# A change to a kernel

A Trainium2 kernel in raw Bass. Each change is traced through the code before it is run; then its result is given, and at the end why.

## The inputs

From the reference program:

~~~python
D_MODEL = 1024
BATCH = 1
SEQ = 512
DEPTH = 1
D_MIX = D_MODEL
CONV_CH = D_MIX // 2
CONV_WIDTH = 31
FOX_HEADS = 8
FOX_HEAD_DIM = 64
FOX_WIDTH = FOX_HEADS * FOX_HEAD_DIM
Q_BLOCK = 128
N_MEM = 256
MEM_HEADS = 4
MEM_HEAD_DIM = 128
MEM_INNER = MEM_HEADS * MEM_HEAD_DIM
D_FF = 4 * D_MODEL
EPS = 1e-6
NEG_INF = -1e30
IN_COLS = 2 * CONV_CH + 3 * FOX_WIDTH + FOX_HEADS
DEPTH_2 = 2
N_MIXERS = 2
N_MLA_LAYERS = (DEPTH_2 + 1) // N_MIXERS
N_HYENA_LAYERS = DEPTH_2 // N_MIXERS
MLA_HEADS = 8
QK_NOPE_DIM = 128
QK_ROPE_DIM = 64
V_HEAD_DIM = 128
Q_LORA_RANK = 384
KV_LORA_RANK = 256
MLA_IN_DIM = Q_LORA_RANK + KV_LORA_RANK + QK_ROPE_DIM
ROPE_THETA = 10000.0
HYENA_ORDER = 2
HYENA_EMB_DIM = 33
HYENA_FILTER_WIDTH = 64
HYENA_FAST_DECAY = 0.3
HYENA_SLOW_DECAY = 1.5
HYENA_TARGET = 1e-2
SHORT_CONV_WIDTH = 3
D_FF_2 = 2816
FFN_CONV_WIDTH = 3
NORM_EPS = 1e-5
RMS_EPS = 1e-6
DEEPNORM_ALPHA = (2.0 * DEPTH_2) ** 0.25
DEEPNORM_BETA = (8.0 * DEPTH_2) ** -0.25
def setup_inputs(seed=0):
    out = dict(first_inputs(seed))
    for name, value in second_inputs(seed + 1).items():
        if name != "x":
            out[name + "_2"] = value
    return out
def setup_inputs(seed=0):
    import zlib
    import numpy as np
    out = dict(_drawn_inputs(seed))
    spreads = {}
    factors = {'mla_g_q_2': 8.0,
     'mla_g_kv_2': 8.0,
     'hy_freq_2': 4.566,
     'hy_d_bias_2': 4.884,
     'ln1_b_2': 2.675}
    for name, (base, spread) in spreads.items():
        noise = np.random.default_rng([zlib.crc32(name.encode()), seed]).standard_normal(out[name].shape)
        drawn = base * np.exp(spread * noise) if base else spread * noise
        out[name] = __import__('jax').numpy.asarray(drawn.astype(out[name].dtype))
    for name, factor in factors.items():
        out[name] = (out[name] * factor).astype(out[name].dtype)
    return out
~~~

## The kernel

This version passes the check below. Parts that the changes do not touch are left out, as marked.

~~~python
from contextlib import ExitStack
import numpy as np
import concourse.bass as bass
from concourse import mybir
F = mybir.dt.float32
R = mybir.dt.float32r
I32 = mybir.dt.int32
ALU = mybir.AluOpType
ACT = mybir.ActivationFunctionType
AX = mybir.AxisListType.X
S = 512
D = 1024
# ... lines 13 to 22 left out
MLA_SCALE = float(192.0 ** -0.5)
# ... lines 24 to 37 left out
CHUNKS = [
    ("dft_cs", 0, 2048), ("dft_kx", 0, 256), *[("win_ag", i, 2048) for i in range(4)], *[("win_v", i, 2048) for i in range(2)],
    *[("win_qk", i, 2048) for i in range(4)], *[("w_mk", i, 2048) for i in range(2)],
    *[("w_out", i, 2048) for i in range(4)],
# ... lines 42 to 51 stand in the diff
for _o in range(2):
    CHUNKS += [("dft_z", 0, 2048), ("dft_i", 0, 2048)]
CHUNKS += [("hy_o", i, 2048) for i in range(4)]
CHUNKS += [("up2_1", i, 2048) for i in range(22)] + [("down2_1", i, 2048) for i in range(11)]
CH = {}
# ... lines 57 to 62 left out
    def then_inc(self, sem, n):
        return self
QUIET = Quiet()
class Values:
# ... lines 67 to 70 left out
    def up(self, sem, *names, by=1):
        n = self.count[id(sem)] = self.count.get(id(sem), 0) + by
        for name in names:
            self.value[name] = (sem, n)
        return sem, by
    def now(self, sem):
        return sem, self.count.get(id(sem), 0)
    def at(self, *name):
        if not self.final:
            return None, 0
        return self.value[name]
class Lane:
    def __init__(self, eng):
        self.eng, self.passed = eng, {}
    def wait_ge(self, sem, value):
        if self.eng is None or self.passed.get(id(sem), 0) >= value:
            return
        self.eng.wait_ge(sem, value)
        self.passed[id(sem)] = value
    def mm(self, out, lhs, rhs, start, stop, shared=False):
        if self.eng is None:
            return QUIET
        if shared:
            return self.eng.matmul(out, lhs, rhs, start=start, stop=stop, skip_group_check=True)
        return self.eng.matmul(out, lhs, rhs, start=start, stop=stop)
    def mm3(self, out, lh, ll, rh, rl, start, stop, shared=False):
        self.mm(out, ll, rh, start, False, shared)
        self.mm(out, lh, rl, False, False, shared)
        return self.mm(out, lh, rh, False, stop, shared)
    def turn(self, out, src, ident):
        return QUIET if self.eng is None else self.eng.transpose(out, src, ident)
    def act(self, out, src, fn, scale=1.0, bias=0.0, total=None):
        if self.eng is None:
            return QUIET
        if total is not None:
            return self.eng.activation(out, src, fn, bias=bias, scale=scale, accum_out=total)
        if fn == ACT.Copy:
            return self.eng.activation(out, src, fn, scale=scale)
        return self.eng.activation(out, src, fn, scale=scale, bias=bias)
    def copy(self, out, src, scale=1.0):
        return self.act(out, src, ACT.Copy, scale)
    def tt(self, out, a, b, op):
        return QUIET if self.eng is None else self.eng.tensor_tensor(out, a, b, op)
    def ts(self, out, a, s1, s2, o1, o2=None):
        if self.eng is None:
            return QUIET
        if s2 is None:
            return self.eng.tensor_scalar(out, a, s1, None, o1)
        return self.eng.tensor_scalar(out, a, s1, s2, o1, o2)
# ... lines 120 to 123 left out
    def low(self, out, src, high):
        return self.tt(out, src, high.bitcast(F), ALU.subtract)
    def recip(self, out, src):
        return QUIET if self.eng is None else self.eng.reciprocal(out, src)
    def rmax(self, out, src):
        return QUIET if self.eng is None else self.eng.reduce_max(out, src, AX)
# ... lines 130 to 137 left out
        self.n, self.order, self.slot, self.before = n, [], {}, {}
    def add(self, *name):
        k = len(self.order)
        self.slot[name] = k % self.n
        self.before[name] = self.order[k - self.n] if k >= self.n else None
        self.order.append(name)
def temporaries():
    ring = Ring(4)
# ... lines 146 to 159 left out
    for n in range(32):
        ring.add("up", n)
    for n in range(8):
        ring.add("y3", n)
    for n in range(5):
# ... lines 165 to 177 stand in the diff
                ring.add("fu", d // 2, n)
        if d == 2:
            for n in range(24):
                ring.add("hy", n)
# ... lines 182 to 194 left out
def build(nc, t):
    es = ExitStack()
    BASE = 16512
    def sb(name, kb, shape, dt=F):
        return nc.alloc_sbuf_tensor_at(name, shape, dt, offset=BASE + int(kb * 1024))
    def sem(name):
        return es.enter_context(nc.semaphore(name))
    with es:
        psum = [es.enter_context(nc.psum_tensor(f"ps{i}", [128, 512], F)) for i in range(8)]
        acc, act_tile, dve_tile, pool_tile = sem("acc"), sem("act_tile"), sem("dve_tile"), sem("pool_tile")
        w_high, w_low, w_low2 = sem("w_high"), sem("w_low"), sem("w_low2")
        w_land = [sem(f"w_land{i}") for i in range(2)]
        kd_stored = [sem(f"kd_stored{i}") for i in range(16)]
        kb_land = [sem("kb_land0"), sem("kb_land1")]
# ... lines 209 to 215 stand in the diff
        V = Values()
        up, at, now = V.up, V.at, V.now
        ring = temporaries()
# ... lines 219 to 223 left out
        PAR = sb("PAR", 72, [128, NPC])
        IDT = sb("IDT", 75, [128, 128])
# ... lines 226 to 231 stand in the diff
        A = 90
        FW = sb("FW", A, [64, 4096])
# ... lines 234 to 287 left out
        Y2 = sb("Y2", A + 32, [128, 8, 512])
        Y3 = sb("Y3", A + 32, [128, 8, 512])
# ... lines 290 to 296 stand in the diff
        CVL = sb("CVL", A + 48, [128, 2, 512], R)
        KRH = sb("KRH", A + 52, [128, 512], R)
        KRL = sb("KRL", A + 54, [128, 512], R)
        CS = sb("CS", A + 56, [128, 512])
        SN = sb("SN", A + 58, [128, 512])
        POSI = sb("POSI", A + 88, [128, 512], I32)
        ANG = sb("ANG", A + 90, [128, 512])
        AN2 = sb("AN2", A + 92, [128, 512])
# ... lines 305 to 312 stand in the diff
        V2L = sb("V2L", A + 84, [128, 4, 256], R)
        PA = sb("PA", A + 88, [128, 4, 512])
        PAH = sb("PAH", A + 96, [128, 4, 512], R)
        PAL = sb("PAL", A + 104, [128, 4, 512], R)
        QRS = sb("QRS", A + 112, [128, 512])
        PADB = [sb(f"PAD{i}", A + 76 + 2.25 * i, [128, 514]) for i in range(4)]
        VG = [sb(f"VG{i}", A + 32 + 16 * i, [128, 8, 512]) for i in range(3)]
# ... lines 320 to 325 left out
        KB = [sb(f"KB{i}", 8 * i, [128, 2048]) for i in range(2)]
# ... lines 327 to 333 left out
        def bank(*group):
            return psum[bank_of[group]]
        def tmp(*name):
            return TMP[ring.slot[name]]
        def blk(i):
            return slice(128 * i, 128 * i + 128)
# ... lines 340 to 350 left out
        def tensor_program(pe):
            turn, held, tenant, begun = [0], set(), [None] * 8, set()
            def open_bank(*group, hold=False):
                while turn[0] % 8 in held:
                    turn[0] += 1
                i = turn[0] % 8
                turn[0] += 1
                if hold:
                    held.add(i)
                if tenant[i] is not None:
                    pe.wait_ge(*at("free", *tenant[i]))
                tenant[i] = group
                bank_of[group] = i
                return psum[i]
# ... lines 365 to 379 left out
            def column_sum(parts, nb=4):
                for group, ap, need, freed, done in parts:
                    ps = bank(*group) if group in begun else open_bank(*group, hold=True)
                    pe.wait_ge(*at(*need))
# ... lines 384 to 387 left out
                    if freed and done:
                        ins.then_inc(*up(acc, ("tf", *freed), done))
                    elif freed:
                        ins.then_inc(*up(acc, ("tf", *freed)))
                    elif done:
                        ins.then_inc(*up(acc, done))
                    if done:
                        close(*group)
            def spread(*group, slot, nb=4):
                ps = open_bank(*group)
                pe.wait_ge(*at("col", *group))
                for b in range(nb):
                    ins = pe.mm(ps[:, blk(b)], SM[:, slot + b:slot + b + 1].to_broadcast([128, 128]), IDT[:],
                                b == 0, b == nb - 1, shared=True)
                ins.then_inc(*up(acc, group))
            def total(*group, ap, need):
# ... lines 404 to 410 stand in the diff
                    return pe.mm3(ps[:], wh[:, col:col + 128], wl[:, col:col + 128], *operand(k), k == 0, k == KT - 1)
                for c, n in enumerate(chunks):
                    wh, wl = chunk(n)
                    if c == 0 and head:
                        ps = [open_bank(group, base + m, hold=True) for m in range(MT)]
                        for k in range(KT):
                            for m in range(MT):
                                ins = step(ps[m], m, k, wh, wl)
                                if k == KT - 1:
                                    ins.then_inc(*up(acc, (group, base + m), *[("w_used", n)] * (m == MT - 1)))
# ... lines 421 to 423 left out
                            if between and k < KT - 1:
                                between(k)
                    else:
                        for m in range(MT):
                            g = base + c * MT + m
# ... lines 429 to 434 stand in the diff
            def feat(k):
                return HH[:, k, :], HL[:, k, :]
            for l in range(3):
                ps = open_bank("mlp", l)
# ... lines 439 to 445 left out
                pe.mm(ps[0:64, :], lhs, rhs, True, True).then_inc(*up(acc, ("mlp", l)))
            def make_h(sgn, o, c, rb):
                for q in (rb, 2 + rb):
# ... lines 449 to 452 left out
                    pe.mm3(ps[:], H3H[:, blk(q)], H3L[:, blk(q)], WPH[:, w:w + 512], WPL[:, w:w + 512],
                           True, True).then_inc(*up(acc, ("h", sgn, o, q, c)))
            def spectrum(n, o, kind, part, nm, between=None):
                wh, wl = chunk(n)
                for c in range(2):
                    for m in range(nm):
                        ps = open_bank("sp", o, kind, m, c)
                        for kt in range(2):
                            col = kt * 128 * nm + 128 * m + 1024 * part
# ... lines 462 to 511 left out
            for c, n in enumerate(CH["win_v"]):
                wh, wl = chunk(n)
# ... lines 514 to 522 left out
            def qk_tile(n):
                if n >= 8:
                    return
                wh, wl = chunk(CH["win_qk"][n // 2])
# ... lines 527 to 612 left out
            for c, n in enumerate(CH["w_mv"]):
                wh, wl = chunk(n)
# ... lines 615 to 623 left out
            def mem_q(n):
                w = CH["w_mq"][n // 2]
                wh, wl = chunk(w)
                ps = open_bank("mq", n)
                for k in range(8):
                    col = (2 * k + n % 2) * 128
# ... lines 630 to 673 left out
            def down(group, chunks, after):
                ps = [open_bank(group, m) for m in range(8)]
                def step(m, k, kk, wh, wl):
                    col = kk * 1024 + 128 * m
# ... lines 678 to 680 left out
                for c, n in enumerate(chunks[:-1]):
                    wh, wl = chunk(n)
                    for kk in range(2):
# ... lines 684 to 686 left out
                        ins.then_inc(*up(acc, (group, "used", k), *[("w_used", n)] * kk))
                wh, wl = chunk(chunks[-1])
                for m in range(8):
                    for kk in range(2):
                        ins = step(m, 2 * len(chunks) - 2 + kk, kk, wh, wl)
                    ins.then_inc(*up(acc, (group, m), *[("w_used", chunks[-1])] * (m == 7)))
                    if after:
# ... lines 694 to 721 stand in the diff
                    ps = open_bank("kn", p, m)
                    for k in range(2):
                        col = k * 512 + m * 128
                        pe.wait_ge(*at("cvn", k))
                        ins = pe.mm3(ps[:], wh[:, col:col + 128], wl[:, col:col + 128], CVH[:, k, :], CVL[:, k, :],
                                     k == 0, k == 1)
                    ins.then_inc(*up(acc, ("kn", p, m)))
            def mla_v(p):
# ... lines 730 to 753 stand in the diff
                    for i in range(4):
                        pe.wait_ge(*at("lp", h, i))
                        ins = pe.turn(ps[:, blk(i)], PA[:, i, blk(j)], IDT[:])
                    ins.then_inc(*up(acc, ("lt", h, j)))
            def mla_pv(h):
# ... lines 759 to 769 stand in the diff
            for p in range(4):
                mla_t(2 * p)
                mla_s(2 * p + 1)
                mla_pv(2 * p)
# ... lines 774 to 779 stand in the diff
                mla_pv(2 * p + 1)
# ... lines 781 to 812 left out
            for o in range(2):
                n = CH["dft_z"][o]
                wh, wl = chunk(n)
                for m in range(4):
                    for part in range(2):
                        odd = 2 * (part ^ (m // 2))
                        for c in range(2):
                            ps = open_bank("zf", o, m, part, c)
                            for kt in range(2):
                                col = kt * 1024 + 256 * m + 128 * part
# ... lines 823 to 829 left out
                wh, wl = chunk(n)
                def istep(m, k):
                    part, mf = k % 2, k // 2
                    h = part ^ (mf // 2)
                    col = 256 * (4 * part + mf)
# ... lines 835 to 854 left out
        def scalar_program(act):
            done = [0]
            def weights(n):
                while done[0] <= min(n, len(CHUNKS) - 1):
                    i = done[0]
                    done[0] += 1
                    cols, s = CHUNKS[i][2], i % 2
                    act.wait_ge(*at("w_land", i))
                    if i >= 2:
                        act.wait_ge(*at("w_used", i - 2))
                    act.copy(WH[s][:, 0:cols], W32[s][:, 0:cols]).then_inc(*up(w_high, ("w_high", i)))
            def out(*names):
                return up(act_tile, *names)
            def high(dst, src, name, scale=1.0):
                act.copy(dst, src, scale).then_inc(*out((*name, "hi")))
# ... lines 870 to 952 left out
            def root(sums, slot, eps, nb=4):
                act.wait_ge(*at(*sums))
                act.act(SM[:, slot:slot + nb], bank(*sums)[:, 0:nb], ACT.Sqrt, 1.0, par(eps)).then_inc(
                    *out(("root", *sums), ("free", *sums)))
# ... lines 957 to 1122 left out
            def mem_exp(h):
                for i in range(4):
                    need = [("mt", h - 1, 1)] if h else []
# ... lines 1126 to 1180 left out
            act.act(SN[:], ANG[:], ACT.Sin).then_inc(*out(("sine",)))
            act.act(AN2[:], ANG[:], ACT.Abs).then_inc(*out())
            act.wait_ge(*now(act_tile))
            act.act(CS[:], AN2[:], ACT.Sin, -1.0, par("halfpi")).then_inc(*out(("cosine",)))
            roots_next()
            def q_high(n):
                act.wait_ge(*at("nqt", n))
# ... lines 1188 to 1246 stand in the diff
                    if h:
                        act.wait_ge(*at("lo", h - 1))
                    high(PAH[:, j, :], bank("lt", h, j)[:], ("lpt", h, j))
# ... lines 1250 to 1257 stand in the diff
                mla_turned(2 * p)
# ... lines 1259 to 1266 stand in the diff
                mla_out(2 * p + 1)
                if p < 3:
                    mla_v(p + 1)
            def deep(d, n):
                for k in {3: (0,), 4: (1, 2), 5: (3, 4), 6: (5, 6), 7: (7,)}.get(n, ()):
                    act.wait_ge(*at("cx", d, k))
                    act.wait_ge(*at("tf", *ring.before["dc", d, k]))
                    act.act(tmp("dc", d, k)[:], X[:, k, :], ACT.Square, ROOT_D).then_inc(*out(("dcq", d, k)))
            def deep_norm(d, ahead, split=True):
                g, b = (("ln1_g0", "ln1_b0"), ("ln2_g0", "ln2_b0"), ("ln1_g1", "ln1_b1"), ("ln2_g1", "ln2_b1"))[d]
                act.wait_ge(*at("var", d))
                act.act(SM[:, 24:28], SM[:, 24:28], ACT.Sqrt, 1.0, par("eps5")).then_inc(*out(("sd", d)))
                for k in range(8):
# ... lines 1280 to 1282 left out
                    act.act(X[:, k, :], X[:, k, :], ACT.Identity, par(g, k), par(b, k)).then_inc(
# ... lines 1284 to 1365 left out
        def vector_program(dve):
            taps = [0]
            def out(*names):
                return up(dve_tile, *names)
            def weights(n):
                cols, s = CHUNKS[n][2], n % 2
                h = cols // 2
                dve.wait_ge(*at("w_high", n))
                dve.low(WL[s][:, h:cols], W32[s][:, h:cols], WH[s][:, h:cols]).then_inc(*up(w_low2, ("w_low2", n)))
            def low(dst, src, hi, name, *names):
                dve.wait_ge(*at(*name, "hi"))
                dve.low(dst, src, hi).then_inc(*out(name, *names))
            def vacant(*name):
                if ring.before[name] is not None:
                    dve.wait_ge(*at("tf", *ring.before[name]))
# ... lines 1381 to 1546 left out
            def maximum(group, nk, scale, slot):
                i = group[2]
                mx = SM[:, slot + i:slot + i + 1]
                dve.wait_ge(*at(*group))
                dve.rmax(mx, bank(*group)[:, 0:nk]).then_inc(*out())
                dve.wait_ge(*now(dve_tile))
                dve.ts(mx, mx, scale, -1.0, ALU.mult, ALU.mult).then_inc(*out(("max", *group)))
                dve.wait_ge(*at("exp", *group))
                dve.recip(SM[:, slot + 8 + i:slot + 9 + i], SM[:, slot + 4 + i:slot + 5 + i]).then_inc(
                    *out(("rcp", *group)))
# ... lines 1557 to 1651 left out
            def mem_soft(h):
                slot = 32 * (h % 2) + 160
# ... lines 1654 to 1679 left out
            for n in range(32):
# ... lines 1681 to 1685 left out
                dve.wait_ge(*now(dve_tile))
# ... lines 1687 to 1693 left out
            dve.wait_ge(*at("pos"))
            dve.cast(ANG[:], POSI[:]).then_inc(*out())
            dve.wait_ge(*now(dve_tile))
            dve.ts(ANG[:], ANG[:], par("inv"), None, ALU.mult).then_inc(*out())
            reduce_angle(ANG[:], 128, ("angle",))
            dve.wait_ge(*at("sine"))
            dve.ts(SN[:], SN[:], par("sgn"), None, ALU.mult).then_inc(*out(("tab",)))
            def normed(name, group, k, src, g, hi, lo, ready, last):
                dve.wait_ge(*at(group))
                vacant(name, k)
# ... lines 1704 to 1773 stand in the diff
            def deep(d, group, n):
# ... lines 1775 to 1782 left out
            def deep_norm(d, split=True):
                mu, va, sq = SM[:, 12:16], SM[:, 24:28], SM[:, 28:32]
                dve.wait_ge(*at("ds", d))
                dve.ts(mu, bank("ds", d)[:, 0:4], 1.0 / D, None, ALU.mult).then_inc(*out(("col", "mu", d), ("free", "ds", d)))
                dve.wait_ge(*now(dve_tile))
                dve.tt(sq, mu, mu, ALU.mult).then_inc(*out())
                dve.wait_ge(*now(dve_tile))
# ... lines 1790 to 1792 left out
                dve.recip(SM[:, 20:24], va).then_inc(*out(("col", "rstd", d)))
                for k in range(9):
                    if k < 8:
# ... lines 1796 to 1798 left out
                        dve.wait_ge(*now(dve_tile))
# ... lines 1800 to 1857 left out
            for o in range(2):
                for m in range(4):
                    for c in range(2):
                        kr = KB[m % 2][:, half(c)]
# ... lines 1862 to 1918 left out
            def weights(n):
                while done[0] <= min(n, len(CHUNKS) - 1):
                    i = done[0]
                    done[0] += 1
                    cols, s = CHUNKS[i][2] // (2 if i in SHARED else 1), i % 2
                    pool.wait_ge(*at("w_high", i))
                    step = 512 if i in PIECES else cols
                    for q in range(0, cols, step):
                        p = slice(q, q + step)
                        ins = pool.low(WL[s][:, p], W32[s][:, p], WH[s][:, p])
                    ins.then_inc(*up(w_low, ("w_low", i)))
            def out(*names):
                return up(pool_tile, *names)
# ... lines 1932 to 2096 left out
        def sync_program(sp):
            def load(name, dst, src):
                sp.dma(dst, src).then_inc(*up(land[name], (name,), by=16))
            def weights(*chunks):
                for n in chunks:
                    name, i, cols = CHUNKS[n]
                    if n >= 2:
                        sp.wait_ge(*at("w_high", n - 2))
                        sp.wait_ge(*at("w_low", n - 2))
                        if n - 2 in SHARED:
                            sp.wait_ge(*at("w_low2", n - 2))
                    sp.dma(W32[n % 2][:, 0:cols], t[name][i]).then_inc(*up(w_land[n % 2], ("w_land", n), by=16))
# ... lines 2109 to 2156 left out
            for q, (dst, src, row) in enumerate([(QA, CHI, 0), (QA, CLO, 1), (KA, NHI, 2), (KA, NLO, 3)]):
                for g in range(2):
                    sp.dma(dst[row:row + 97:32, g, :].bitcast(F), src[4 * g:4 * g + 4, :].bitcast(F)).then_inc(
                        *up(land[f"aug{q}{g}"], ("aug", q, g), by=16))
# ... lines 2161 to 2174 stand in the diff
                if o:
                    sp.wait_ge(*at("kbu", 0, 0))
# ... lines 2177 to 2183 stand in the diff
                    elif o:
                        sp.wait_ge(*at("kbu", 0, m + 2))
                    else:
                        sp.wait_ge(*at("xs"))
                    for k in range(36):
                        sp.wait_ge(*at("kd", k))
# ... lines 2190 to 2200 stand in the diff
            for k in range(8):
                sp.wait_ge(*at(f"out{k}"))
# ... lines 2203 to 2222 left out
def layout(v):
    f32 = np.float32
    o = {}
    def cut(w, kt, mt):
        K, M = w.shape
        n = M // (128 * mt)
        return np.ascontiguousarray(w.reshape(kt, 128, n, mt * 128).transpose(2, 1, 0, 3).reshape(n, 128, -1))
# ... lines 2230 to 2243 left out
    o["w_mq"] = cut(v["w_mq"][0], 8, 2)
    o["w_mo"] = cut(v["w_mo"][0], 4, 4)
    o["w_up"] = cut(v["w_up"][0], 8, 2)
# ... lines 2247 to 2261 stand in the diff
    o["mla_o"] = cut(v["mla_w_o_2"][0], 8, 2)
    o["hy_in"] = cut(v["hy_w_in_2"][0], 8, 2)
    o["hy_o"] = cut(v["hy_w_o_2"][0], 8, 2)
    for l in range(2):
        up = v["ffn_w_up_2"][l]
# ... lines 2267 to 2298 left out
    fs = np.zeros((64, 256), f32)
# ... lines 2300 to 2305 left out
    def feat(x):
        return np.ascontiguousarray(x.T.reshape(8, 128, -1).transpose(1, 0, 2))
    o["xt"] = feat(v["x"][0])
    o["memt"] = feat(v["mem"][0])
# ... lines 2310 to 2316 stand in the diff
        p[:, POFF[name]:POFF[name] + c.shape[1]] = c
    for n, k in (("g_mix_pre", "norm_mix_pre"), ("g_mix_post", "norm_mix_post"), ("g_mem_pre", "norm_mem_pre"),
# ... lines 2319 to 2354 left out
~~~

## The check

Each version is built for the chip and then run in the instruction-level simulator with its race detector on. The run must end, and the outputs must be finite and agree with the reference within bounds. A version can fail by a data race, a semaphore race, a deadlock, NaN or inf, wrong values, a read of memory that it has not written, or a refusal by the build. The simulator fills memory that was never written with NaN and refuses most reads of bytes that still belong to an earlier tile. The race detector takes semaphore waits and drains, with what follows from them, as order. Queue order serves between TensorE's matmuls and transposes, except in the row-tile case below; on another engine it does not order a compute instruction's write after an earlier compute instruction's read, whatever the distance. It also counts as data races, when nothing orders them, two engines on one PSUM bank and 32-partition quadrant, reads included; two matmuls from different row tiles of one tiling mode into one bank and quadrant; and two Pool instructions in which different Q7 cores both read or both write the same 16 partitions, the cores being counted from each operand's start partition. A wait on an engine's compute instruction covers its earlier compute instructions. Most reads of SBUF or PSUM bytes last written under another tensor's name are refused, padding included.

## Change 1, to the kernel above

~~~diff
--- before.py
+++ after.py
@@ -42,10 +42,10 @@
     *[("w_mv", i, 2048) for i in range(2)],
     *[("w_mq", i, 2048) for i in range(2)], *[("w_mo", i, 2048) for i in range(2)],
     *[("w_up", i, 2048) for i in range(16)], *[("w_down", i, 2048) for i in range(16)],
-    *[("mla_in", i, 2048) for i in range(3)], ("mla_inx", 0, 1024),
+    *[("mla_in", i, 2048) for i in range(3)],
 ]
 for _p in range(4):
-    CHUNKS += [("uq", _p, 1536), ("ukv", _p, 1024)]
+    CHUNKS += [("uq", _p, 1152), ("ukv", _p, 1024)]
 CHUNKS += [("mla_o", i, 2048) for i in range(4)]
 CHUNKS += [("up2_0", i, 2048) for i in range(22)] + [("down2_0", i, 2048) for i in range(11)]
 CHUNKS += [("hy_in", i, 2048) for i in range(12)]
@@ -165,13 +165,10 @@
         ring.add("cq", n)
     for k in range(3):
         ring.add("nq", k)
-    ring.add("rk", 0)
-    ring.add("rk", 1)
     for k in range(2):
         ring.add("nv", k)
     for p in range(4):
-        ring.add("rq", p, 0)
-        ring.add("rq", p, 1)
+        ring.add("rq", p)
     for d in range(4):
         if d in (1, 3):
             for n in range(44):
@@ -209,7 +206,7 @@
         kx_land = sem("kx_land")
         land = {}
         for name in ("par", "idt", "mk", "zf", "f1", "fw", "dec", "wf", "e0", "e000", "e001", "e010", "e011",
-                     "tri", "mem", "pos", "xs", "xl",
+                     "tri", "mem", "pos", "swap", "xs", "xl",
                      *[f"x{k}" for k in range(8)], *[f"aug{q}{g}" for q in range(4) for g in range(2)],
                      *[f"out{k}" for k in range(8)]):
             land[name] = sem("c_" + name)
@@ -226,6 +223,7 @@
         ONE = sb("ONE", 75.5, [128, 128])
         IDR = sb("IDR", 76, [128, 128], R)
         MKR = sb("MKR", 76.5, [128, 128], R)
+        SWAP = sb("SWAP", 76.5, [128, 128])
         SM = sb("SM", 77, [128, 256])
         TMP = [sb(f"TMP{i}", 78 + 2 * i, [128, 512]) for i in range(6)]
         RS, DG = TMP[4], TMP[5]
@@ -290,7 +288,7 @@
         MID = sb("MID", A + 32, [128, 32, 512])
         MRH = [sb(f"MRH{i}", A + 96 + 2 * i, [128, 512], R) for i in range(5)]
         MRL = [sb(f"MRL{i}", A + 106 + 2 * i, [128, 512], R) for i in range(5)]
-        CQF = sb("CQF", A + 60, [128, 6, 512])
+        CQF = sb("CQF", A + 66, [128, 5, 512])
         CQH = sb("CQH", A + 32, [128, 3, 512], R)
         CQL = sb("CQL", A + 38, [128, 3, 512], R)
         CVH = sb("CVH", A + 44, [128, 2, 512], R)
@@ -305,8 +303,7 @@
         KRS = sb("KRS", A + 94, [128, 512])
         QNH = sb("QNH", A + 60, [128, 2, 512], R)
         QNL = sb("QNL", A + 64, [128, 2, 512], R)
-        QRH = sb("QRH", A + 68, [128, 512], R)
-        QRL = sb("QRL", A + 70, [128, 512], R)
+        QR = [sb(f"QR{i}", A + 68 + 2 * i, [128, 512], R) for i in range(2)]
         KNH = sb("KNH", A + 72, [128, 2, 512], R)
         KNL = sb("KNL", A + 76, [128, 2, 512], R)
         V2H = sb("V2H", A + 80, [128, 4, 256], R)
@@ -404,7 +401,7 @@
                 ps = open_bank(*group)
                 pe.wait_ge(*at(*need))
                 pe.mm(ps[:], ONE[:], ap, True, True).then_inc(*up(acc, group))
-            def gemm(group, chunks, KT, MT, operand, need, after=None, between=None, base=0, head=True):
+            def gemm(group, chunks, KT, MT, operand, need, after=None, between=None, base=0, head=True, within=None):
                 def step(ps, m, k, wh, wl):
                     col = (k * MT + m) * 128
                     pe.wait_ge(*at(*need(k)))
@@ -429,6 +426,8 @@
                             ps = open_bank(group, g)
                             for k in range(KT):
                                 ins = step(ps, m, k, wh, wl)
+                                if within and k == KT // 2:
+                                    within(g)
                             ins.then_inc(*up(acc, (group, g), *[("w_used", n)] * (m == MT - 1)))
                             if after:
                                 after(g)
@@ -694,28 +693,32 @@
                         after(m)
             down("dn", CH["w_down"], None)
             post(3, "y3")
-            def after_in(n):
+            def swap(*group, src, need):
+                ps = open_bank(*group)
+                pe.wait_ge(*at("swap"))
+                pe.wait_ge(*at(*need))
+                pe.mm(ps[:], SWAP[:], src, True, True).then_inc(*up(acc, group))
+            def within_in(n):
                 if n == 4:
                     column_sum([(("cqs",), DG, ("cqadd", 1), None, None),
                                 (("cqs",), tmp("cq", 2), ("cqsq", 2), ("cq", 2), ("cqs",))])
                 if n == 5:
                     spread("nq", slot=12)
-            gemm("mi", CH["mla_in"], 8, 2, feat, lambda k: ("hn", 3, k), after_in)
+            gemm("mi", CH["mla_in"], 8, 2, feat, lambda k: ("hn", 3, k), within=within_in)
+            swap("kx", src=KRS[:], need=("krs",))
             column_sum([(("cvs",), tmp("cq", n), ("cqsq", n), ("cq", n), ("cvs",) if n == 4 else None)
                         for n in (3, 4)])
-            gemm("mx", CH["mla_inx"], 8, 1, feat, lambda k: ("hn", 3, k))
-            spread("nv", slot=20)
             def mla_uq(p):
                 n = CH["uq"][p]
                 wh, wl = chunk(n)
-                for m in range(4):
+                for m in range(3):
                     ps = open_bank("uq", p, m)
                     for k in range(3):
-                        col = (k * 4 + m) * 128
+                        col = (k * 3 + m) * 128
                         pe.wait_ge(*at("cqn", k))
                         ins = pe.mm3(ps[:], wh[:, col:col + 128], wl[:, col:col + 128], CQH[:, k, :], CQL[:, k, :],
                                      k == 0, k == 2)
-                    ins.then_inc(*up(acc, ("uq", p, m), *[("w_used", n)] * (m == 3)))
+                    ins.then_inc(*up(acc, ("uq", p, m), *[("w_used", n)] * (m == 2)))
             def mla_k(p):
                 wh, wl = chunk(CH["ukv"][p])
                 for m in range(2):
@@ -730,24 +733,26 @@
                 n = CH["ukv"][p]
                 wh, wl = chunk(n)
                 for b in range(4):
-                    ps = open_bank("v2", p, b)
+                    c = 256 * (b % 2)
+                    if c == 0:
+                        ps = open_bank("v2", p, b // 2)
                     for k in range(2):
                         col = k * 512 + 256
-                        ins = pe.mm3(ps[:, 0:256], CVH[:, k, blk(b)], CVL[:, k, blk(b)], wh[:, col:col + 256],
+                        ins = pe.mm3(ps[:, c:c + 256], CVH[:, k, blk(b)], CVL[:, k, blk(b)], wh[:, col:col + 256],
                                      wl[:, col:col + 256], k == 0, k == 1)
-                    ins.then_inc(*up(acc, ("v2", p, b), *[("w_used", n)] * (b == 3)))
+                    if c:
+                        ins.then_inc(*up(acc, ("v2", p, b // 2), *[("w_used", n)] * (b == 3)))
             def mla_s(h):
                 p, hh = h // 2, h % 2
-                hd = slice(64 * hh, 64 * hh + 64)
                 for i in range(4):
                     ps = open_bank("ls", h, i)
                     pe.wait_ge(*at("qn", p, hh))
                     pe.wait_ge(*at("kn_", p, hh))
                     pe.mm3(ps[:], QNH[:, hh, blk(i)], QNL[:, hh, blk(i)], KNH[:, hh, :], KNL[:, hh, :], True, False)
-                    pe.wait_ge(*at("qr", p))
+                    pe.wait_ge(*at("qr", p, hh))
                     pe.wait_ge(*at("kr"))
-                    pe.mm3(ps[:], QRH[hd, blk(i)], QRL[hd, blk(i)], KRH[hd, :], KRL[hd, :],
-                           False, True).then_inc(*up(acc, ("ls", h, i)))
+                    pe.mm(ps[:], QR[hh][:, blk(i)], KRL[:], False, False)
+                    pe.mm(ps[:], QR[hh][:, blk(i)], KRH[:], False, True).then_inc(*up(acc, ("ls", h, i)))
             def mla_t(h):
                 for j in range(4):
                     ps = open_bank("lt", h, j)
@@ -759,11 +764,15 @@
                 ps = open_bank("lo", h)
                 for j in range(4):
                     pe.wait_ge(*at("lpt", h, j))
-                    pe.wait_ge(*at("vl", h // 2, j))
+                    pe.wait_ge(*at("vl", h // 2, j // 2))
                     ins = pe.mm3(ps[:], V2H[:, j, blk(h % 2)], V2L[:, j, blk(h % 2)], PAH[:, j, :], PAL[:, j, :],
                                  j == 0, j == 3)
                 ins.then_inc(*up(acc, ("lo", h)))
+            def swap_q(p):
+                swap("qx", p, src=QRS[:], need=("qrs", p))
             mla_uq(0)
+            spread("nv", slot=20)
+            swap_q(0)
             mla_k(0)
             mla_s(0)
             mla_v(0)
@@ -774,6 +783,7 @@
                 if p < 3:
                     mla_uq(p + 1)
                     mla_k(p + 1)
+                    swap_q(p + 1)
                 mla_t(2 * p + 1)
                 if p < 3:
                     mla_s(2 * p + 2)
@@ -1188,59 +1198,70 @@
                 high(CQH[:, n, :], tmp("nq", n)[:], ("cqn", n))
             for c, n in enumerate(CH["mla_in"]):
                 weights(n + 1)
-                for i in (2 * c, 2 * c + 1):
-                    if i == 5:
-                        root(("cqs",), 8, "eps6")
-                    act.wait_ge(*at("mi", i))
-                    if i < 5:
+                for m in (2 * c, 2 * c + 1):
+                    i = m - 1
+                    act.wait_ge(*at("mi", m))
+                    if m:
                         for k in range(8):
                             act.wait_ge(*at("xr", 3, k))
-                        act.copy(CQF[:, i, :], bank("mi", i)[:]).then_inc(*out(("cqf", i)))
+                        act.copy(CQF[:, i, :], bank("mi", m)[:]).then_inc(*out(("cqf", i)))
                         act.wait_ge(*at("tf", *ring.before["cq", i]))
-                        act.act(tmp("cq", i)[:], bank("mi", i)[:], ACT.Square, (384.0 if i < 3 else 256.0) ** -0.5).then_inc(
-                            *out(("cqsq", i), ("free", "mi", i)))
+                        act.act(tmp("cq", i)[:], bank("mi", m)[:], ACT.Square, (384.0 if i < 3 else 256.0) ** -0.5).then_inc(
+                            *out(("cqsq", i), ("free", "mi", m)))
                     else:
                         act.wait_ge(*at("angle"))
-                        act.copy(KRS[:], bank("mi", 5)[:]).then_inc(*out(("krs",), ("free", "mi", 5)))
-                        for k in range(3):
-                            q_high(k)
+                        act.copy(KRS[:], bank("mi", 0)[:]).then_inc(*out(("krs",)))
+                    if m == 4:
+                        root(("cqs",), 8, "eps6")
+            for k in range(3):
+                q_high(k)
             root(("cvs",), 16, "eps6")
-            weights(CH["mla_inx"][0] + 1)
+            weights(CH["uq"][0] + 1)
             act.wait_ge(*at("rkt"))
-            high(KRH[:], tmp("rk", 0)[:], ("kr",))
-            for k in range(2):
-                act.wait_ge(*at("nvt", k))
-                high(CVH[:, k, :], tmp("nv", k)[:], ("cvn", k))
-            def mla_uq(p):
+            high(KRH[:], AN2[:], ("kr",))
+            def query(p):
+                act.wait_ge(*at("uq", p, 2))
+                if p:
+                    act.wait_ge(*at("qx", p - 1))
+                act.copy(QRS[:], bank("uq", p, 2)[:]).then_inc(*out(("qrs", p)))
+            def nope(p):
                 weights(CH["uq"][p] + 1)
                 for m in range(2):
                     act.wait_ge(*at("uq", p, m))
                     if p:
                         act.wait_ge(*at("ls", 2 * p - 1, 3))
                     else:
-                        act.wait_ge(*at("nvt", 1))
+                        act.wait_ge(*at("nqt", 2))
                     high(QNH[:, m, :], bank("uq", p, m)[:], ("qn", p, m))
-                act.wait_ge(*at("uq", p, 2))
-                if p:
-                    act.wait_ge(*at("rqt", p - 1))
-                act.copy(QRS[:], bank("uq", p, 2)[:]).then_inc(*out(("qrs", p), ("free", "uq", p, 2)))
+            def rotated(p):
                 act.wait_ge(*at("rqt", p))
-                high(QRH[:], tmp("rq", p, 0)[:], ("qr", p))
+                for m in range(2):
+                    hd = slice(64 * m, 64 * m + 64)
+                    high(QR[m][hd, :], tmp("rq", p)[hd, :], ("qr", p, m))
+            nope(0)
+            query(0)
+            for k in range(2):
+                act.wait_ge(*at("nvt", k))
+                high(CVH[:, k, :], tmp("nv", k)[:], ("cvn", k))
             def mla_k(p):
                 weights(CH["ukv"][p] + 1)
                 for m in range(2):
                     act.wait_ge(*at("kn", p, m))
                     high(KNH[:, m, :], bank("kn", p, m)[:], ("kn_", p, m))
             def mla_v(p):
-                for b in range(4):
+                for b in range(2):
                     act.wait_ge(*at("v2", p, b))
                     if p:
                         act.wait_ge(*at("lo", 2 * p - 1))
-                    high(V2H[:, b, :], bank("v2", p, b)[:, 0:256], ("vl", p, b))
+                    high(V2H[:, 2 * b:2 * b + 2, :], bank("v2", p, b)[:].rearrange("p (a c) -> p a c", a=2), ("vl", p, b))
             def mla_exp(h):
                 for i in range(4):
                     need = [("lt", h - 1, 3)] if h else [("kr",), ("krs",)]
                     expo(("ls", h, i), PA[:, i, :], 512, MLA_SCALE, 32 * (h % 2) + 160, *need)
+                for i in range(4):
+                    s = 32 * (h % 2) + 168 + i
+                    act.wait_ge(*at("rcp", "ls", h))
+                    act.act(PA[:, i, :], PA[:, i, :], ACT.Identity, SM[:, s:s + 1]).then_inc(*out(("lp", h, i)))
             def mla_turned(h):
                 for j in range(4):
                     act.wait_ge(*at("lt", h, j))
@@ -1250,8 +1271,8 @@
             def mla_out(h):
                 act.wait_ge(*at("lo", h))
                 high(HH[:, h, :], bank("lo", h)[:], ("lom", h))
-            mla_uq(0)
             mla_k(0)
+            rotated(0)
             mla_exp(0)
             mla_v(0)
             for p in range(4):
@@ -1259,8 +1280,10 @@
                 mla_exp(2 * p + 1)
                 mla_out(2 * p)
                 if p < 3:
-                    mla_uq(p + 1)
+                    nope(p + 1)
+                    query(p + 1)
                     mla_k(p + 1)
+                    rotated(p + 1)
                 mla_turned(2 * p + 1)
                 if p < 3:
                     mla_exp(2 * p + 2)
@@ -1704,70 +1727,85 @@
                 dve.stt(tmp(name, k)[:], src, par(g, k), bank(group)[:], ALU.mult, ALU.mult).then_inc(
                     *out((name + "t", k), *[("free", group)] * last))
                 low(lo, tmp(name, k)[:], hi, (ready, k), ("tf", name, k))
+            dve.wait_ge(*at("cosine"))
+            dve.wait_ge(*at("krs"))
+            dve.tt(AN2[:], bank("mi", 0)[:], CS[:], ALU.mult).then_inc(*out(("free", "mi", 0)))
             inverse(("cqs",), 8, [("col", "nq")])
             for k in range(3):
                 dve.wait_ge(*at("cqf", k))
                 normed("nq", "nq", k, CQF[:, k, :], "g_q", CQH[:, k, :], CQL[:, k, :], "cqn", k == 2)
+            def rope(plain, copied, swapped, dst, name):
+                x = bank(*swapped)[:]
+                if plain:
+                    dve.wait_ge(*at(*copied))
+                    dve.tt(dst, bank(*plain)[:], CS[:], ALU.mult).then_inc(*out(("free", *plain)))
+                dve.wait_ge(*at(*swapped))
+                dve.tt(x, x, SN[:], ALU.mult).then_inc(*out())
+                dve.wait_ge(*now(dve_tile))
+                dve.tt(dst, dst, x, ALU.add).then_inc(*out(name, ("free", *swapped)))
+            rope(None, None, ("kx",), AN2[:], ("rkt",))
+            low(KRL[:], AN2[:], KRH[:], ("kr",))
             inverse(("cvs",), 16, [("col", "nv")])
-            def rope(a, b, t1, t2, freed, name, *names):
-                dve.tt(t1, a, CS[:], ALU.mult).then_inc(*out())
-                dve.tt(t2, b, SN[:], ALU.mult).then_inc(*out(freed))
-                dve.wait_ge(*now(dve_tile))
-                dve.tt(t1, t1, t2, ALU.add).then_inc(*out(name, *names))
-            dve.wait_ge(*at("cosine"))
-            dve.wait_ge(*at("tab"))
-            dve.wait_ge(*at("krs"))
-            dve.wait_ge(*at("mx", 0))
-            vacant("rk", 0)
-            vacant("rk", 1)
-            rope(KRS[:], bank("mx", 0)[:], tmp("rk", 0)[:], tmp("rk", 1)[:], ("free", "mx", 0), ("rkt",),
-                 ("tf", "rk", 1))
-            low(KRL[:], tmp("rk", 0)[:], KRH[:], ("kr",), ("tf", "rk", 0))
+            def nope(p):
+                for m in range(2):
+                    low(QNL[:, m, :], bank("uq", p, m)[:], QNH[:, m, :], ("qn", p, m), ("free", "uq", p, m))
+            nope(0)
             for k in range(2):
                 dve.wait_ge(*at("cqf", 3 + k))
                 normed("nv", "nv", k, CQF[:, 3 + k, :], "g_kv", CVH[:, k, :], CVL[:, k, :], "cvn", k == 1)
-            def mla_uq(p):
+            def turn_q(p):
+                vacant("rq", p)
+                if p:
+                    dve.wait_ge(*at("ls", 2 * p - 1, 3))
+                rope(("uq", p, 2), ("qrs", p), ("qx", p), tmp("rq", p)[:], ("rqt", p))
+            def rotated(p):
                 for m in range(2):
-                    low(QNL[:, m, :], bank("uq", p, m)[:], QNH[:, m, :], ("qn", p, m), ("free", "uq", p, m))
-                dve.wait_ge(*at("qrs", p))
-                dve.wait_ge(*at("uq", p, 3))
-                vacant("rq", p, 0)
-                vacant("rq", p, 1)
-                rope(QRS[:], bank("uq", p, 3)[:], tmp("rq", p, 0)[:], tmp("rq", p, 1)[:], ("free", "uq", p, 3),
-                     ("rqt", p), ("tf", "rq", p, 1))
-                low(QRL[:], tmp("rq", p, 0)[:], QRH[:], ("qr", p), ("tf", "rq", p, 0))
+                    hd, other = slice(64 * m, 64 * m + 64), slice(64 - 64 * m, 128 - 64 * m)
+                    low(QR[m][other, :], tmp("rq", p)[hd, :], QR[m][hd, :], ("qr", p, m), *[("tf", "rq", p)] * m)
             def mla_k(p):
                 for m in range(2):
                     low(KNL[:, m, :], bank("kn", p, m)[:], KNH[:, m, :], ("kn_", p, m), ("free", "kn", p, m))
             def mla_v(p):
-                for b in range(4):
-                    low(V2L[:, b, :], bank("v2", p, b)[:, 0:256], V2H[:, b, :], ("vl", p, b), ("free", "v2", p, b))
-            def mla_soft(h):
+                for b in range(2):
+                    low(V2L[:, 2 * b:2 * b + 2, :], bank("v2", p, b)[:].rearrange("p (a c) -> p a c", a=2),
+                        V2H[:, 2 * b:2 * b + 2, :], ("vl", p, b), ("free", "v2", p, b))
+            def mla_max(h):
                 slot = 32 * (h % 2) + 160
                 for i in range(4):
-                    maximum(("ls", h, i), 512, MLA_SCALE, slot)
+                    mx = SM[:, slot + i:slot + i + 1]
+                    dve.wait_ge(*at("ls", h, i))
+                    dve.rmax(mx, bank("ls", h, i)[:]).then_inc(*out())
                     dve.wait_ge(*now(dve_tile))
-                    dve.ts(PA[:, i, :], PA[:, i, :], SM[:, slot + 8 + i:slot + 9 + i], None, ALU.mult).then_inc(
-                        *out(("lp", h, i)))
+                    dve.ts(mx, mx, MLA_SCALE, -1.0, ALU.mult, ALU.mult).then_inc(*out(("max", "ls", h, i)))
+            def mla_rcp(h):
+                slot = 32 * (h % 2) + 164
+                dve.wait_ge(*at("exp", "ls", h, 3))
+                dve.recip(SM[:, slot + 4:slot + 8], SM[:, slot:slot + 4]).then_inc(*out(("rcp", "ls", h)))
             def mla_turned(h):
                 for j in range(4):
                     low(PAL[:, j, :], bank("lt", h, j)[:], PAH[:, j, :], ("lpt", h, j), ("free", "lt", h, j))
             def mla_out(h):
                 low(HL[:, h, :], bank("lo", h)[:], HH[:, h, :], ("lom", h), ("free", "lo", h))
-            mla_uq(0)
+            turn_q(0)
             mla_k(0)
-            mla_soft(0)
+            rotated(0)
+            mla_max(0)
+            mla_rcp(0)
             mla_v(0)
             for p in range(4):
                 mla_turned(2 * p)
-                mla_soft(2 * p + 1)
+                mla_max(2 * p + 1)
+                mla_rcp(2 * p + 1)
                 mla_out(2 * p)
                 if p < 3:
-                    mla_uq(p + 1)
+                    nope(p + 1)
                     mla_k(p + 1)
+                    turn_q(p + 1)
+                    rotated(p + 1)
                 mla_turned(2 * p + 1)
                 if p < 3:
-                    mla_soft(2 * p + 2)
+                    mla_max(2 * p + 2)
+                    mla_rcp(2 * p + 2)
                 mla_out(2 * p + 1)
                 if p < 3:
                     mla_v(p + 1)
@@ -2161,14 +2199,17 @@
             weights(*range(7, 15))
             sp.wait_ge(*at("qk", 7))
             load("mem", MX[:], t["memt"])
-            weights(*range(15, 60))
+            weights(*range(15, 59))
+            sp.wait_ge(*at("fs", 7, 3))
+            load("swap", SWAP[:], t["consts"][:, 768:896])
+            weights(59)
             sp.wait_ge(*at("rps", 3))
             load("pos", POSI[:], t["pos"])
-            weights(*range(60, 109))
+            weights(*range(60, 108))
             for k in range(8):
                 sp.wait_ge(*at("x1", 1, k))
             load("xs", XD, X[:])
-            weights(*range(109, 120))
+            weights(*range(108, 119))
             for o in range(2):
                 for i in (22, 23):
                     sp.wait_ge(*at("hyu", i))
@@ -2177,7 +2218,7 @@
                 for k in (8, 9, 26, 27)[2 * o:2 * o + 2]:
                     sp.wait_ge(*at("kd", k))
                 sp.dma(KX[:], KD[o, 8]).then_inc(*up(kx_land, ("kx", o), by=16))
-                weights(120 + 2 * o)
+                weights(119 + 2 * o)
                 for m in range(4):
                     if m >= 2:
                         sp.wait_ge(*at("kbu", o, m - 2))
@@ -2190,11 +2231,11 @@
                     sp.dma(KB[m % 2][:].rearrange("p (a c) -> p a c", a=2),
                            KD[o, 2 * m:2 * m + 2].rearrange("a p c -> p a c")).then_inc(
                         *up(kb_land[m % 2], ("kb", o, m), by=16))
-                weights(121 + 2 * o)
+                weights(120 + 2 * o)
             sp.wait_ge(*at("kbu", 1, 2))
             sp.wait_ge(*at("kbu", 1, 3))
             load("xl", X[:], XD)
-            weights(*range(124, len(CHUNKS)))
+            weights(*range(123, len(CHUNKS)))
             for k in range(8):
                 sp.wait_ge(*at("x1", 3, k))
                 load(f"out{k}", t["out"][:, k, :], X[:, k, :])
@@ -2247,15 +2288,12 @@
     o["w_down"] = rows(v["w_down"][0], 2)
     mi = v["mla_w_in_2"][0]
     kr = mi[:, 640:704]
-    sw = np.concatenate([kr[:, 32:64], kr[:, 0:32]], 1)
-    o["mla_in"] = cut(np.concatenate([mi[:, 0:640], kr, kr], 1), 8, 2)
-    o["mla_inx"] = cut(np.concatenate([sw, sw], 1), 8, 1)
+    o["mla_in"] = cut(np.concatenate([kr, kr, mi[:, 0:640]], 1), 8, 2)
     uq = v["mla_w_uq_2"][0].reshape(384, 8, 192)
     qn, q1, q2 = uq[:, :, 0:128], uq[:, :, 128:160], uq[:, :, 160:192]
     qr = np.concatenate([q1, q2], 2)
-    qs = np.concatenate([q2, q1], 2)
-    uqp = np.concatenate([qn.reshape(384, 4, 256), qr.reshape(384, 4, 128), qs.reshape(384, 4, 128)], 2)
-    o["uq"] = cut(uqp.reshape(384, 2048), 3, 4)
+    uqp = np.concatenate([qn.reshape(384, 4, 256), qr.reshape(384, 4, 128)], 2)
+    o["uq"] = cut(uqp.reshape(384, 1536), 3, 3)
     ukv = v["mla_w_ukv_2"][0].reshape(256, 4, 2, 256)
     ukp = np.concatenate([ukv[..., 0:128].reshape(256, 4, 256), ukv[..., 128:256].reshape(256, 4, 256)], 2)
     o["ukv"] = cut(ukp.reshape(256, 2048), 2, 4)
@@ -2310,7 +2348,7 @@
     o["pos"] = np.ascontiguousarray(np.broadcast_to(v["positions_2"], (128, 512)))
     i_, j_ = np.arange(128)[:, None], np.arange(128)[None]
     o["consts"] = np.concatenate([np.eye(128), np.where(j_ <= i_, 0.0, -1e30), (i_ <= j_) * 1.0,
-                                  np.ones((128, 384))], 1).astype(f32)
+                                  np.ones((128, 384)), np.eye(128)[np.arange(128) ^ 32]], 1).astype(f32)
     p = np.zeros((128, NPC), f32)
     def put(name, x):
         c = x.reshape(-1, 128).T
~~~

### Trace

1. The diff in order.
   - CHUNKS loses `mla_inx`, and `uq` shrinks from 1536 to 1152 columns.
   - The ring loses `rk`, and `rq` has one entry per p.
   - There is a new semaphore `swap`, and `SWAP` is placed over `MKR` at 76.5.
   - `CQF` becomes 5 tiles at A+66. `QRH/QRL` become `QR[0..1]`.
   - `gemm` gets `within`, a `swap` matmul is added, `mla_v` packs two blocks per bank, and `mla_s` uses `QR`.
   - ScalarE: the order of `mi` changes, `query/nope/rotated` are split out, and it now normalises PA.
   - VectorE: a new `rope` works in PSUM, and max and reciprocal are split.
   - Sync indices drop by one. The layouts and `consts` change.

2. Chunk numbers. Counting gives w_down 40-55, mla_in 56-58, uq0 59, ukv0 60, mla_o 67-70, up2_0 71-92, down2_0 93-103, hy_in 104-115, and 116-119 for the DFTs. The old list had everything after 58 one higher. Sync issues 15..58, 59, 60..107, 108..118, 119, 120, 121, 122, then 123 on: none skipped. Position 59 still waits for `w_high` 57 before `pos`, exactly the index the old code needed there, so the sine, which comes after `pos`, gains no cycle.

3. Layout. `cut(uqp,3,3)`: 1536/384 = 4 chunks of 3·384 = 1152 columns, and `col = (k*3+m)*128` tops at 1024+128. `mla_in` is 768 wide, 3 chunks; tile 0 is kr,kr, tiles 1-3 are the q latent, 4-5 the kv latent, matching `i = m - 1`. `consts` has 128·3+384 = 768 columns before the permutation, so 768:896 is right. The permutation r^32 turns [q1,q2] into [q2,q1] in each 64 rows and is symmetric, so a transposed lhs does no harm. How SHARED and PIECES are formed is left out. A 512-step over 1152 would matter only if `uq` were in them, and no printed line says so.

4. Does SWAP overwrite MKR while it is read? Sync waits `at("fs", 7, 3)`, the last Fox score by its name. TensorE completes in order, so earlier mask matmuls are covered. The Fox lines are left out. `pe.wait_ge(*at("swap"))` precedes the first read, and the bytes are then under the name SWAP.

5. CQF bytes, relative to A: 66-76. QNH 60-64, QNL 64-68, QR 68-72, KNH 72-76.
   - QNL over CQF[0]: VectorE `nope(0)` waits `qn` hi, and ScalarE issued that after `nqt 2`. The reads are complete.
   - QR over CQF[1..2]: `rotated` waits `rqt`, later on the same VectorE count than nqt.
   - KNH over CQF[3..4]: `kn` matmuls wait `cvn 1`, after both nv reads.
   - CQF over MID: the `xr` waits stand before the first copy.

   No early write there.

6. KRS (94-96) is now written before the loop's `xr` waits, and it lies over MID[31]. ScalarE waits `mi 0` and `angle`; `angle` needs `pos`, and `pos` waits `rps 3`, a TensorE group that follows all of `dn`. So MID has been consumed.

7. AN2 (92-94). `cosine` covers ScalarE's read of it, and the product waits `krs`, so the two readers of bank mi 0 are apart. ScalarE's `high(KRH, AN2)` waits `rkt`. PA[2] and PA[3] lie over AN2 and KRS: `mla_exp(0)` needs `kr`, whose low follows the kx matmul and the KRH copy.

8. The removed wait on `tab`: does VectorE read SN while its sign product is in flight? Before `rope(("kx",))`, normed nq's lows wait for ScalarE's `cqn` hi, which waited for `nqt`, a higher dve_tile count than tab. This orders it without the explicit wait.

9. The new rope. `tt(x, x, SN)` has one PSUM input and a 4-byte PSUM output, which the Trainium skill's PSUM page allows. Then `wait now`, then the add with one PSUM input. ScalarE's QRS copy of bank uq 2 precedes the product by `qrs`. QRS for p+1 waits `qx p`. A tmp slot: rq 0 follows nq 1, rq 1 nq 2, rq 2 nv 0, rq 3 nv 1; all have `tf`. rq's own `tf` is on the m = 1 low, after the ScalarE read.

10. QR contents. m=0: rows 0-63 high, 64-127 low; m=1: rows 64-127 high, `other` = 0:64. Both inputs of the low start on one partition and only its output starts elsewhere. The Trainium skill judges hangs by the two inputs' quadrants, and its held rule keeps input and output start quadrants apart, so a shifted output is an ordinary case. KRH and KRL hold kr in both halves, so QR·KRL + QR·KRH gives (qh+ql)(kh+kl) of the right head. All 128 rows are written before `("qr", p, m)`. For p+1, `turn_q` waits `ls(2p+1, 3)` before `rqt`, so no matmul still reads QR.

11. PSUM v2: b=0 at columns 0-255, b=1 at 256-511. The second start clears bits, not data, and the first group has already stopped. The evacuation waits for b=1's matmul, rearranged [128,2,256] into V2H 0:2; b=2,3 go to 2:4. `vl` j//2 fits.

12. Softmax. Maxima 160+i, sums 164+i, reciprocals 168+i, shifted by 32 for odd heads. `mla_rcp` reads 164..167 and writes 168..171; ScalarE reads 168+i after `rcp`. rcp waits exp 3, which covers exps 0-2, so the in-place Identity is ordered as well. Head h+2's max comes after `rcp` waited for the exps of h+1. VectorE on bank i+1 and ScalarE on bank i are different banks. PA for the next head waits `lt(h-1,3)`.

13. Is there a cycle? Banks by hand, mi0 = 0: mi1-4 = 1-4, cqs 5, mi5 6, nq 7, kx 0 (freed by the AN2 product), cvs 1, uq0 2,3,4, nv 5, qx 6, kn 7,0, ls0 1-4, v2 5,6. ls0 3 on bank 4 needs turn_q(0), which needs only qx. Then lt0 7,0,1,2; ls1 3-6; lo0 7; uq1 0,1,2; kn 3,4; qx 5; lt1 6,7,0,1; ls2 2-5, with bank 2 freed by turn_q(1). ScalarE's `query(1)` precedes its `mla_k(1)` and needs only uq and qx 0.
    - `within(4)` needs cqsq 2, from mi 3. `within(5)` needs nq's column, from the root after m = 4; mi 4 is finished.
    - nq 2 needs `tf cq 3`: column_sum after kx, which needs krs, swap and bank 0, freed by the AN2 product ahead of the nq products.
    - ukv1's `w_used` of ukv0 arrives with v2 0's last block.

    Nothing waits on itself.

14. Weighing. No fault is met in the printed lines. Riskiest is QR over CQF with its half-written rows; `dve.wait_ge(*at("ls", 2 * p - 1, 3))` and the `rqt` wait close it. Left-out SHARED/PIECES and the Fox group remain as residual doubt. The forecast is that this version passes.

Verdict before the run: it passes the check (chance of passing: 80 in 100).

### Result

The version passed the check. It also gave the right result on a Trainium2 chip.

## Why change 1 passed

A near version read memory that it had not written, or went out of bounds:

~~~text
RuntimeError: Attempt to read data for sbuf tensor CQF_144 (id: 101) accessed memory that's potentially conflicting with
  - QNL_158 (line 196, 
~~~

From that version to this one:

~~~diff
--- before.py
+++ after.py
@@ -289,5 +289,5 @@
         MRH = [sb(f"MRH{i}", A + 96 + 2 * i, [128, 512], R) for i in range(5)]
         MRL = [sb(f"MRL{i}", A + 106 + 2 * i, [128, 512], R) for i in range(5)]
-        CQF = sb("CQF", A + 60, [128, 6, 512])
+        CQF = sb("CQF", A + 66, [128, 5, 512])
         CQH = sb("CQH", A + 32, [128, 3, 512], R)
         CQL = sb("CQL", A + 38, [128, 3, 512], R)
~~~

The tightest place is the reuse of `CQF` while some of its tiles are still unread. The new order on the vector side runs `nope(0)` before the two `normed("nv", ...)` calls, so `QNL` (A+64 to A+68) is written while `CQF[:, 3, :]` and `CQF[:, 4, :]` are still needed.

`CQF = sb("CQF", A + 66, [128, 5, 512])` keeps this right. Tile 0 lies at 66-68 under `QNL`. Tiles 1 and 2 at 68-72 lie under `QR`, and tiles 3 and 4 at 72-76 under `KNH`. Tile 0 is read by the first nq product, and ScalarE's `act.wait_ge(*at("nqt", 2))` precedes the `qn` copies that `QNL`'s writes wait for. `QR` is written after `rqt`, later than the nv reads. `KNH` needs `kn`, whose matmuls wait for `cvn`.

With A + 60, tile 3 lies at 66-68, which is `QNL[:, 1, :]`. `nope(0)` overwrites it and the nv product then reads it. The message names this pair, `CQF` read against `QNL`; tile 3 is likely the one, since tile 2 (64-66) is read before `nope(0)`. The deciding rule, that most reads of bytes last written under another tensor's name are refused, comes from the check and the message. On a chip the near version would likely normalise wrong data (not run).

The trace in hindsight. The forecast was right. Step 5 decided it: its offsets, and the waits it gives for `QNL`, `QR` and `KNH`, recount correctly and cover the place where the near version broke. Step 14 calls `QR` over `CQF` the riskiest access; the near run shows that `QNL` over `CQF` was the closer one. Of the two lines it quotes, only the `rqt` wait protects `CQF`, since the `ls` wait stands under `if p`. Steps 3 and 4 rested partly on left-out lines (SHARED and PIECES, the Fox scores), and the pass settles those doubts for the simulator; the chip run gave the right result as well.

To carry over. When a change moves one consumer's writes ahead of another's reads, recompute in bytes which tiles of an overlaid buffer are still unread at each write, and check that the new offset leaves only consumed tiles beneath it.
